# A change to a kernel

A Trainium2 kernel in raw Bass. Each change is traced through the code before it is run; then its result is given, and at the end why.

## The inputs

From the reference program:

~~~python
D_MODEL = 1024
BATCH = 1
SEQ = 512
DEPTH = 2
HEAD_DIM = 64
SCALE = HEAD_DIM ** -0.5
ROPE_THETA = 10000.0
NORM_EPS = 1e-5
BAND = 128
A_HEADS = 8
A_KV_HEADS = 2
A_GROUP = A_HEADS // A_KV_HEADS
CMP_BLOCK = 32
CMP_STRIDE = 16
CMP_HIDDEN = 256
SEL_BLOCK = 64
SEL_TOPK = 16
NSA_WINDOW = 512
NSA_QBLOCK = 64
N_BRANCH = 3
B_HEADS = 8
B_KV_HEADS = 2
B_GROUP = B_HEADS // B_KV_HEADS
B_WINDOW = 128
C_HEADS = 16
C_PATTERNS = ((128, 1), (512, 4), (2048, 16))
A_Q = A_HEADS * HEAD_DIM
A_KV = A_KV_HEADS * HEAD_DIM
A_GATES = A_HEADS * N_BRANCH
B_Q = B_HEADS * HEAD_DIM
B_KV = B_KV_HEADS * HEAD_DIM
EVEN_IN = A_Q + 6 * A_KV + A_GATES + B_Q + 2 * B_KV
EVEN_MIX = A_Q + B_Q
ODD_IN = 3 * C_HEADS * HEAD_DIM
ODD_MIX = C_HEADS * HEAD_DIM
FFN_HIDDEN = -(-8 * D_MODEL // (3 * 256)) * 256
N_EVEN = (DEPTH + 1) // 2
N_ODD = DEPTH // 2
N_EVEN_2 = (DEPTH + 1) // 2
N_ODD_2 = DEPTH // 2
EPS = 1e-6
NEG_INF = -1e30
Q_BLOCK = 128
FOX_WIDTH = D_MODEL // 2
FOX_HEAD_DIM = 64
def setup_inputs(seed=0):
    out = dict(first_inputs(seed))
    for name, value in second_inputs(seed + 1).items():
        if name != "x":
            out[name + "_2"] = value
    return out
def setup_inputs(seed=0):
    import zlib
    import numpy as np
    out = dict(_drawn_inputs(seed))
    spreads = {}
    factors = {'attn_norm': 3.366,
     'cmp_pe_k': 8.0,
     'cmp_pe_v': 5.282,
     'sinks': 5.37,
     'g_mix_post_2': 2.758,
     'g_cross_pre_2': 3.58,
     'g_cross_post_2': 3.038,
     'g_ffn_pre_2': 2.822,
     'g_ffn_post_2': 4.235,
     'c_conv_b_2': 4.156,
     'c_b_a_2': 54.064,
     'c_b_i_2': 23.384}
    for name, (base, spread) in spreads.items():
        noise = np.random.default_rng([zlib.crc32(name.encode()), seed]).standard_normal(out[name].shape)
        drawn = base * np.exp(spread * noise) if base else spread * noise
        out[name] = __import__('jax').numpy.asarray(drawn.astype(out[name].dtype))
    for name, factor in factors.items():
        out[name] = (out[name] * factor).astype(out[name].dtype)
    return out
~~~

## The kernel

This version passes the check below. Parts that the changes do not touch are left out, as marked.

~~~python
from contextlib import ExitStack
import numpy as np
import concourse.bass as bass
from concourse import mybir
P = 128
D = 1024
KT = D // P
T = 512
TB = T // P
MEM = 256
MB = MEM // P
FF = 2816
FJ = FF // P
# ... lines 14 to 19 left out
RING = 4
LEAD = RING - 1
CLASSIC = 2
# ... lines 23 to 32 left out
def feed_forward_parts(f):
    parts = [(f"gu{f}", 2 * CLASSIC)]
    for part, n in SEGMENTS.items():
        parts += [(f"pairs{f}{part}", 2 * (n - (CLASSIC if part == "a" else 0))), (f"dn{f}{part}", KT)]
# ... lines 37 to 108 left out
SUMS = ["in_e", "gu0", "qkv", "gu1", "final", "ab_in", "mem0", "ab_out", "xq0", "xo0", "gu2", "dn2",
# ... lines 110 to 112 left out
ADDS = {name: KT - 2 if name in ROWS else KT - 1 for name in SUMS}
class Seq:
# ... lines 115 to 121 left out
    def enter(self, i, first, per):
        self.i, self.per, self.base, self.before = i, per, first * per, self.n
    def leave(self, times):
        assert self.n - self.before == self.per, (self.n - self.before, self.per)
        self.n = self.before + times * self.per
# ... lines 127 to 129 left out
def two_stacks(nc, x_in, mem_in, weights, small_in, tables_in, rope_in, cmpmask_in, sel_dram, out):
# ... lines 131 to 133 left out
    with ctx:
# ... lines 135 to 155 left out
        tmpb = sb("tmpb", [P, 2, T])
# ... lines 157 to 174 left out
        hh = place("hh", [P, KT, T], 0, f32r)
# ... lines 176 to 262 left out
        silu_ready, prod_ready = sem("silu_ready"), sem("prod_ready")
        hh_ready, hl_ready = sem("hh_ready"), sem("hl_ready")
# ... lines 265 to 275 left out
        ev_copied, ev_added = sem("ev_copied"), sem("ev_added")
# ... lines 277 to 478 left out
        def _(pool):
# ... lines 480 to 483 left out
            def lows(a, b):
# ... lines 485 to 495 left out
                if whole:
                    before = head // RING - 1
                    with pool.Fori(before, before + whole) as i:
# ... lines 499 to 504 left out
            def sum_up(name):
                first = list(TOGETHER).index(name) * (KT - 1)
                before = sum(ADDS[n] for n in SUMS[:SUMS.index(name)])
                for m in range(1, KT - 1):
                    pool.wait_ge(sq_ready, first + m + 1)
                    if m > 1:
                        pool.wait_ge(acc_ready, before + m - 1)
# ... lines 512 to 526 left out
            def feed_forward_lows(f):
                for part in SEGMENTS:
                    quad_lows(f"pairs{f}{part}")
                    c0 = CHUNK0[f"dn{f}{part}"]
                    lows(c0, c0 + (LEAD if part == "c" else KT))
# ... lines 532 to 571 left out
        def _(pe):
# ... lines 573 to 918 left out
            def pair_products(name, combined=None):
                def body(pair, i):
# ... lines 921 to 941 left out
                    def bank_free(bank):
                        before = {"a": (2, "gate0"), "b": (1, "up0"), "c": (1, "up1")}[bank]
                        pe.wait_ge(ev_added, pair_at(6 * (g - before[0]) + ADDED[before[1]] + EV_FIRST, i, 6))
# ... lines 945 to 972 left out
            def segments(f):
                def combined(k):
                    pe.wait_ge(tl_ready, 4 * f + k + 1)
                for part, n in SEGMENTS.items():
                    pair_products(f"pairs{f}{part}", combined if part == "a" else None)
                    hl_s.n += n
                    def hidden_ready(k):
                        pe.wait_ge(hl_ready, hl_s.n - n + k + 1)
                    linear(f"dn{f}{part}", n, lambda m, k: (hh[:, k, :], hl[:, k, :]), ready=hidden_ready)
# ... lines 982 to 1045 left out
            def rec_bank_free(g):
                before = g - 4
                if before < BANK0["rec"]:
                    pe.wait_ge(evac_done, before + 1)
                    return
                what = [w for w in REC if REC_BANK[w] <= before][-1]
                if what[0] == "l":
                    pe.wait_ge(lru_sig, 4 * what[1] + before - REC_BANK[what] + 1)
# ... lines 1054 to 1080 left out
        class Shared:
            def __init__(self):
# ... lines 1083 to 1086 left out
                self.silu = Seq()
                self.prod = Seq()
                self.hh = Seq()
# ... lines 1090 to 1103 left out
        def _(act):
# ... lines 1105 to 1180 left out
                act.wait_ge(o_done, pairs)
                A(hi[:, 4 * g["half"]:4 * g["half"] + 4, tokens(g["t"])],
                  ps[:, g["bank"], :].rearrange("p (f q) -> p f q", f=4), ACT.Copy).then_inc(mixh_ready, 1)
            def exponential(steps, s0, s, a):
                n, slot = 2 * (s0 + s) + a, (s0 + s) % 4
                act.wait_ge(sm_done, n + 1)
                for i, sg in enumerate(steps[s]):
                    p = pr[:, n % 8, sg["exps"]]
                    last = A(p, p, ACT.Exp, scale=-1.0, bias=negm[:, slot, i, a:a + 1],
                             accum_out=den[:, slot, i, a:a + 1])
                last.then_inc(p_ready, 1)
            def value_tokens(name, dst, steps):
                c0, n_v = CHUNK0[name] + TILES[name], V_CHUNKS[name]
                for v in range(n_v):
                    high(c0 + v + LEAD)
                    s = v - (n_v - BEGUN)
                    if s >= 0:
                        exponential(steps, n_.pairs.n, s, 0)
                        exponential(steps, n_.pairs.n, s, 1)
                    if v % 4 < 3:
                        continue
                    for t in range(TB):
                        if t < TB - 1:
                            act.wait_ge(vtok_ps, n_.vtok.next())
                        else:
                            act.wait_ge(chunk_done, DONE[c0 + v])
                        A(dst[:, v - 3:v + 1, t, :], ps[:, 4 + t, :].rearrange("p (j c) -> p j c", j=4), ACT.Copy,
                          scale=stat[:, 2, t:t + 1]).then_inc(vtok_copied, 1)
            def attention(steps, hooks, hi=xh, begun=0):
                s0 = n_.pairs.n
                n_.pairs.n += len(steps)
                for s in range(begun, len(steps) + LAG):
                    def copy_turned():
                        n = 2 * (s0 + s - TURN) + 1
                        nk = width(steps[s - TURN])
                        act.wait_ge(pt_ready, n + 1)
                        if n >= 4:
                            act.wait_ge(o_done, (n - 3) // 2)
                        A(pt[:, n % 4, 0:nk], ps[:, PT_BANKS[1], 0:nk], ACT.Copy).then_inc(pt_copied[1], 1)
                    if s < len(steps):
                        exponential(steps, s0, s, 0)
                    if TURN <= s < len(steps) + TURN:
                        copy_turned()
                    if s < len(steps):
                        exponential(steps, s0, s, 1)
                    for sg in steps[s - LAG] if s >= LAG else []:
                        if sg["ends"]:
                            split_mix(sg["group"], hi, s0 + s - LAG + 1)
                    for hook in hooks.get(s, []):
                        hook()
            def exp_neg_abs(dst, src):
                act.wait_ge(act_in, n_.act_in.next())
                A(dst, src, ACT.Exp, scale=-1.0).then_inc(act_out, 1)
            def gain_part(k, gname):
                if k >= 2:
                    act.wait_ge(tf_ready, n_.tl.n + k - 1)
                A(x_f[:, k % 2], x[:, k, HALF:T], ACT.Copy, scale=gain(gname, k)).then_inc(xg_ready, 1)
            def combined_high(k):
                act.wait_ge(tf_ready, n_.tl.n + k + 1)
                A(t_hi[:, :, k], t_f[:, k % 2], ACT.Copy).then_inc(th_ready, 1)
                if k == 3:
                    n_.tl.n += 4
            def gate_up(f):
                name = f"gu{f}"
                c0, g0 = CHUNK0[name], BANK0[name]
                gname = f"ffn{f}" if f < 2 else f"ffn_pre{f - 2}"
                if name not in TOGETHER:
                    high(c0 + LEAD)
                combined_high(0)
                gain_part(2, gname)
                combined_high(1)
                gain_part(3, gname)
                if name in TOGETHER:
                    combined_high(2)
                    root_rows()
                    high(c0 + LEAD + 1)
                else:
                    root()
                    high(c0 + LEAD + 1)
                    combined_high(2)
# ... lines 1261 to 1268 stand in the diff
            def classic_high(j):
                act.wait_ge(prod_ready, n_.prod.next())
                A(hh[:, j, :], tmpb[:, j % 2], ACT.Copy).then_inc(hh_ready, 1)
# ... lines 1272 to 1278 stand in the diff
                    used = 6 * (g - 1) + ADDED["bca"[which]]
                    act.wait_ge(ev_added, pair_at(used + EV_FIRST, i, 6))
                    A(ev[:, which], ps[:, pair_banks(name, pair)["abc".index(bank)], 0:HALF],
                      ACT.Copy).then_inc(ev_copied, 1)
                def silu(pair, i):
                    g = PAIR0[name] + pair
                    act.wait_ge(ev_added, pair_at(6 * g + ADDED["gate0"] + EV_FIRST, i, 6))
                    A(gate_bank(pair), gate_bank(pair), ACT.Silu).then_inc(silu_ready, 1)
                def hidden_high(pair, i):
                    act.wait_ge(prod_ready, pair_at(done0 + pair + 1, i, 1))
                    j = j0 + pair
                    dst = hh[:, j, :] if i is None else \
                        hh[:, bass.ds(i * 2 + (j - 2), 1), :].rearrange("p a t -> p (a t)")
                    A(dst, gate_bank(pair), ACT.Copy).then_inc(hh_ready, 1)
                def body(pair, i):
                    last = pair == n - 1
                    def ahead(q):
                        if not last:
                            high_quad(name, pair + 1, q, i)
                        elif q % 2 == 1:
                            high(after + q // 2)
                    copy_part(pair, i, 0, 0, "a")
                    ahead(0)
# ... lines 1302 to 1309 stand in the diff
                        ahead(q)
                    if pair:
                        hidden_high(pair - 1, i)
                    elif part == "a":
                        classic_high(CLASSIC - 1)
                    for q in (5, 6):
                        ahead(q)
                    if last:
                        silu(pair, i)
                        hidden_high(pair, i)
                high_quad(name, 0, QUADS - 1)
                each_pair(act, name, body)
                n_.prod.n += n
            def feed_forward(f, last_part):
                for part in SEGMENTS:
                    pairs(f, part)
                    if part != "c":
                        for m in range(KT):
                            high(CHUNK0[f"dn{f}{part}"] + m + LEAD)
                last_part()
            def down(f, after):
                for m in range(KT):
                    high(CHUNK0[f"dn{f}c"] + m + LEAD)
                    act.wait_ge(evac_done, BANK0[f"dn{f}c"] + m + 1)
                    after(m)
            def squares_out(name, y, added=False):
                for m in range(KT):
                    high(CHUNK0[name] + m + LEAD)
                    if m == KT - 2:
                        load_root()
                    if added and m == KT - 1:
                        act.wait_ge(evac_done, BANK0[name] + m + 1)
                        square_row(y[:, m], m)
                    elif m < KT - 1:
                        act.wait_ge(evac_done, BANK0[name] + m + 1)
                        square_row(y[:, m], m).then_inc(xh_ready, 1)
                    else:
                        act.wait_ge(chunk_done, DONE[CHUNK0[name] + m])
                        square_row(ps[:, (BANK0[name] + m) % 4, :], m)
                root_rows()
            act.wait_ge(pool_set, 1)
            A(tmpb[:, 0, 0:1], ones[:, 0:1], ACT.Copy)
            act.wait_ge(small_in_sem, 16)
            for m in range(KT):
                act.wait_ge(x_in_sem[m // 2], 16)
                A(xh[:, m], x[:, m], ACT.Copy, scale=gain("attn0", m)).then_inc(xh_ready, 1)
                if m == 1:
                    for c in range(FIRST_TILES):
                        high(c)
            high(FIRST_TILES)
            for m in range(KT):
                if m >= 3:
                    act.wait_ge(acc_ready, m - 2)
                A(ps[:, FIRST_SUM, :] if m == 0 else tmpa[:, m % 2], x[:, m], ACT.Square).then_inc(first_sq, 1)
                if m == 2:
                    high(FIRST_TILES + 1)
            n_.acc.n += KT - 1
            def block_half(kv, h, s):
                zv = z_c[h * HD:(h + 1) * HD, kv].rearrange("p (c r s) -> p r c s", r=8, s=2)
                dst = blk[s * HD:(s + 1) * HD]
                A(dst[:, 0:8, h * 31:(h + 1) * 31], zv[:, :, 0:31, s], ACT.Copy)
                return A(dst[:, 8:16, h * 31:(h + 1) * 31], zv[:, :, 1:32, s], ACT.Copy)
            highs = FIRST_TILES + 2
            for m in range(TILES["in_e"]):
                g = BANK0["in_e"] + m
                while highs <= in_e_chunk(m) + LEAD:
                    high(highs)
                    highs += 1
                if m == 0:
                    root()
                    root_rows()
                    act.dma_start(cmask[:], cmpmask_in).then_inc(cmask_in, 16)
                if m in (9, 13):
                    kv = (m - 9) // 4
                    act.wait_ge(chunk_done, DONE[cmp_chunk(4 * kv + 3)])
                    A(hid_t[0:BLK, kv], ps[0:BLK, 4 + kv, 0:256], ACT.Silu).then_inc(cmp_act, 1)
                if m == 1:
                    act.wait_ge(evac_done, 1)
                    for h in range(2):
                        block_half(0, h, 0)
                        last = block_half(0, h, 1)
                    last.then_inc(blk_copied, 1)
                if 2 <= m < 13:
                    src = q_p0[:, m - 5] if 5 <= m < 9 else rot0[:, m % 2, 0]
                    swap_halves(rot0[:, m % 2, 1], src, g)
                if m == 3:
                    act.wait_ge(cmp_blk, 1)
                if 3 <= m < 7:
# ... lines 1398 to 1605 left out
        def _(dve):
# ... lines 1607 to 1707 left out
            def attention(steps, hooks, hi=xh, lo=None):
                s0 = n_.pairs.n
                n_.pairs.n += len(steps)
                for s in range(len(steps) + LAG):
# ... lines 1712 to 1735 left out
                    if 1 <= s <= len(steps):
                        dve.wait_ge(p_ready, 2 * (s0 + s))
                        before, n_segs = (slot - 1) % 4, len(steps[s - 1])
                        V.reciprocal(wgt[:, before, 0:n_segs], den[:, before, 0:n_segs]).then_inc(wgt_ready, 1)
# ... lines 1740 to 1744 left out
            def combine(k, gname):
                n = n_.tl.n + k
                dve.wait_ge(xg_ready, n + 1)
                if k >= 2:
                    dve.wait_ge(tl_ready, n - 1)
                t, lower, upper = t_f[:, k % 2], gain(gname, k), gain(gname, k + 4)
                first, second = slice(0, HALF), slice(HALF, T)
                n1 = mark(V.scalar_tensor_tensor(out=t[:, 0], in0=x[:, k, first], scalar=lower, in1=x_f[:, k % 2],
                                                 op0=ALU.mult, op1=ALU.subtract))
                V.scalar_tensor_tensor(out=t[:, 2], in0=x[:, k + 4, second], scalar=upper, in1=x_f[:, k % 2],
                                       op0=ALU.mult, op1=ALU.subtract)
                dve.wait_ge(dve_self, n1)
                link(V.scalar_tensor_tensor(out=t[:, 1], in0=x[:, k + 4, second], scalar=upper, in1=t[:, 0],
                                            op0=ALU.mult, op1=ALU.add))
                V.scalar_tensor_tensor(out=t[:, 3], in0=x[:, k + 4, first], scalar=upper, in1=t[:, 1],
                                       op0=ALU.mult, op1=ALU.subtract).then_inc(tf_ready, 1)
            def combined_low(k):
                dve.wait_ge(th_ready, n_.tl.n + k + 1)
                V.tensor_tensor(t_lo[:, :, k], t_f[:, k % 2], fp(t_hi)[:, :, k], ALU.subtract).then_inc(tl_ready, 1)
                if k == 3:
                    n_.tl.n += 4
            def sum_weights(name, pair, which, i=None):
                g, c = PAIR0[name] + pair, CHUNK0[name] + 2 * pair
                n = 4 * g
                if which == 3:
                    for a in (c, c + 1):
                        dve.wait_ge(w_in[a % RING], chunk_at(16 * (a // RING + 1), i, 16) - (0 if i is None else 16))
                if g and which in (3, 4):
                    dve.wait_ge(quad_lo, pair_at(4 * (g - 1) + which, i, 4))
                if which in (2, 5):
                    dve.wait_ge(sums_ready, pair_at(n + (1 if which == 2 else 3), i, 4))
                dst = SUM_OF[which]
                if which == 3:
                    ins = V.scalar_tensor_tensor(out=dst, in0=raw(name, pair, 1, 0), scalar=-1.0,
                                                 in1=raw(name, pair, 1, 1), op0=ALU.mult, op1=ALU.subtract)
                elif which == 4:
                    ins = V.tensor_tensor(dst, raw(name, pair, 0, 0), raw(name, pair, 1, 0), ALU.subtract)
                elif which == 2:
                    ins = V.scalar_tensor_tensor(out=dst, in0=SUM_OF[3], scalar=-1.0,
                                                 in1=raw(name, pair, 0, 0), op0=ALU.mult, op1=ALU.subtract)
                else:
                    ins = V.tensor_tensor(dst, raw(name, pair, 0, 1), SUM_OF[2], ALU.subtract)
                ins.then_inc(sums_ready, 1)
            def sums_of_first(name, which=(3, 4, 2, 5)):
                for q in which:
                    sum_weights(name, 0, q)
            def low_of_sum(name, pair, q, i=None):
                dve.wait_ge(hi_ready, pair_at(product_done(name, pair, q), i, QUADS))
                V.tensor_tensor(quad(w_lo, name, q), SUM_OF[q], quad(w_hi, name, q).bitcast(f32),
                                ALU.subtract).then_inc(quad_lo_sum, 1)
            def gate_up(f):
                name, first = f"gu{f}", f"pairs{f}a"
                c0, g0 = CHUNK0[name], BANK0[name]
                gname = f"ffn{f}" if f < 2 else f"ffn_pre{f - 2}"
                def evict(m):
                    dve.wait_ge(chunk_done, DONE[c0 + m])
                    scaled((tmpa if m % 2 else tmpb)[:, m // 2], ps[:, (g0 + m) % 4, :]).then_inc(evac_done, 1)
                def two_sums():
                    sums_of_first(first, (3, 4))
                combine(0, gname)
                combine(1, gname)
                combined_low(0)
                if f < 2:
                    inverse_rms(rstd, 1e-5, meanwhile=two_sums)
                    combine(2, gname)
                    combined_low(1)
                else:
                    combine(2, gname)
                    combined_low(1)
                    inverse_rms_kept(1e-6, meanwhile=two_sums)
                    evict(0)
                    evict(1)
                sums_of_first(first, (2, 5))
                if f < 2:
                    evict(0)
                combine(3, gname)
                if f < 2:
                    evict(1)
                low_of_sum(first, 0, 2)
                combined_low(2)
# ... lines 1825 to 1832 stand in the diff
                V.tensor_tensor(tmpb[:, j % 2], tmpa[:, j % 2], tmpb[:, j % 2], ALU.mult).then_inc(prod_ready, 1)
            def classic_low(j):
                dve.wait_ge(hh_ready, n_.hh.next())
                V.tensor_tensor(hl[:, j, :], tmpb[:, j % 2], fp(hh)[:, j, :], ALU.subtract).then_inc(hl_ready, 1)
# ... lines 1837 to 1843 stand in the diff
                    V.tensor_tensor(gate_bank(pair), gate_bank(pair), tmpb[:, pair % 2],
                                    ALU.mult).then_inc(prod_ready, 1)
                def hidden_low(pair, i):
                    dve.wait_ge(hh_ready, pair_at(hidden + pair + 1, i, 1))
                    j = j0 + pair
                    at = (lambda t: t[:, j, :]) if i is None else \
                        (lambda t: t[:, bass.ds(i * 2 + (j - 2), 1), :].rearrange("p a t -> p (a t)"))
                    V.tensor_tensor(at(hl), gate_bank(pair), at(fp(hh)), ALU.subtract).then_inc(hl_ready, 1)
                def body(pair, i):
                    last, g = pair == n - 1, PAIR0[name] + pair
                    a, b, c = (ps[:, bank, 0:HALF] for bank in pair_banks(name, pair))
                    up, gate = tmpb[:, pair % 2], gate_bank(pair)
                    def done(q):
                        dve.wait_ge(chunk_done, pair_at(product_done(name, pair, q), i, QUADS))
                    def ahead(which):
                        if not last:
                            sum_weights(name, pair + 1, which, i)
                    def low_ahead(q):
                        if not last:
                            low_of_sum(name, pair + 1, q, i)
                    def copied(which):
                        dve.wait_ge(ev_copied, pair_at(3 * g + which + 1, i, 3))
                    def added(what):
# ... lines 1867 to 1876 stand in the diff
                    done(4)
                    copied(2)
                    V.tensor_tensor(gate[:, second], a, ev[:, 2], ALU.add).then_inc(ev_added, 1)
                    if pair:
                        hidden_product(pair - 1, i)
                    elif part == "a":
                        classic_product(CLASSIC - 1)
                    low_ahead(2)
                    done(5)
                    copied(1)
                    V.tensor_tensor(c, c, ev[:, 1], ALU.add).then_inc(ev_added, 1)
                    added("a")
                    V.tensor_tensor(gate[:, second], gate[:, second], rstd[:, second], ALU.mult)
                    added("c")
                    V.tensor_tensor(up[:, second], c, rstd[:, second], ALU.mult).then_inc(ev_added, 1)
                    if pair:
                        hidden_low(pair - 1, i)
                    elif part == "a":
                        classic_low(CLASSIC - 1)
                    done(6)
                    V.tensor_tensor(gate[:, first], a, rstd[:, first], ALU.mult).then_inc(ev_added, 1)
                    low_ahead(5)
                    if last:
                        hidden_product(pair, i)
                        hidden_low(pair, i)
                if part != "a":
                    low_of_sum(name, 0, 2)
                    low_of_sum(name, 0, 5)
                each_pair(dve, name, body)
                n_.silu.n += n
                n_.hh.n += n
            def down_part(f, part, evac):
                for m in range(KT):
                    dve.wait_ge(chunk_done, DONE[CHUNK0[f"dn{f}{part}"] + m])
                    evac(m, ps[:, (BANK0[f"dn{f}{part}"] + m) % 4, :]).then_inc(evac_done, 1)
                    if m == 4:
                        sums_of_first(f"pairs{f}{chr(ord(part) + 1)}")
            def feed_forward(f, first, more):
                pairs(f, "a")
                down_part(f, "a", first)
                pairs(f, "b")
                down_part(f, "b", more)
                pairs(f, "c")
            def down(f, evac, then):
                for m in range(KT):
                    dve.wait_ge(chunk_done, DONE[CHUNK0[f"dn{f}c"] + m])
                    evac(m, ps[:, (BANK0[f"dn{f}c"] + m) % 4, :]).then_inc(evac_done, 1)
                    if m:
                        then(m - 1)
                then(KT - 1)
            def residual(m, bank):
                return V.tensor_tensor(x[:, m], bank, x[:, m], ALU.add)
            def residual_out(name, gname):
                for m, bank in tiles(name):
                    residual(m, bank).then_inc(evac_done, 1)
                    if m:
                        publish(m - 1, gname)
                publish(KT - 1, gname)
            dve.wait_ge(small_in_sem, 16)
            V.memset(stat[:], 1.0).then_inc(rows_set, 1)
            V.engine_nop().then_inc(ev_added, EV_FIRST)
            V.tensor_scalar(negsink[:], col("sink", 0, 8), -1.0, None, ALU.mult)
            def decay_rates():
                magnitude(lp[:, 0], col("lam", 0, 8)).then_inc(act_in, 1)
                dve.wait_ge(act_out, n_.act_out.next())
                log1p_of(lp[:, 1], lp[:, 0], lp[:, 2], lp[:, 3])
                link(V.tensor_scalar(lp[:, 0], col("lam", 0, 8), -1.0, 0.0, ALU.mult, ALU.max))
                link(V.tensor_tensor(lp[:, 0], lp[:, 0], lp[:, 2], ALU.add))
                V.tensor_scalar(c4[:], lp[:, 0], 4.0, None, ALU.mult)
                link(V.tensor_scalar(c8[:], lp[:, 0], -8.0, None, ALU.mult))
            def first_low(m):
                dve.wait_ge(xh_ready, n_.xh.next())
                V.scalar_tensor_tensor(out=xl[:, m], in0=x[:, m], scalar=gain("attn0", m), in1=fp(xh)[:, m],
                                       op0=ALU.mult, op1=ALU.subtract).then_inc(xl_ready, 1)
                n_.xl.next()
            for m in range(2):
                first_low(m)
            for c in range(FIRST_TILES):
                dve.wait_ge(hi_ready, c + 1)
                V.tensor_tensor(w_lo[:, c], w_raw[:, c], fp(w_hi)[:, c], ALU.subtract).then_inc(lo_ready, 1)
            for m in range(2, KT):
                first_low(m)
            for m in range(1, KT):
                dve.wait_ge(first_sq, m + 1)
                if m > 1:
                    dve.wait_ge(acc_ready, n_.acc.n)
                V.tensor_tensor(acc[:] if m == KT - 1 else ps[:, FIRST_SUM, :], ps[:, FIRST_SUM, :],
                                tmpa[:, m % 2], ALU.add).then_inc(acc_ready, 1)
                n_.acc.next()
            dve.wait_ge(const_in, CONST_DMAS * 16)
            pending = None
            for m in range(TILES["in_e"]):
                dve.wait_ge(chunk_done, DONE[in_e_chunk(m)])
                bank = ps[:, (BANK0["in_e"] + m) % 4, :]
                if m == 0:
                    inverse_rms(rstd, 1e-5)
                    V.memset(blk_h[:, :, :, 62:BLK].bitcast(f32), 0.0)
                    V.memset(blk_l[:, :, :, 62:BLK].bitcast(f32), 0.0)
                if m == 11:
                    V.memset(v_diag[:], 0.0)
                    link(V.memset(kc_t[:], 0.0))
                dst = (z_c[:, m] if m < 2 else rot0[:, m % 2, 0] if m < 5
# ... lines 1979 to 2359 left out
def _sel():
    s = np.zeros((P, 4, P), np.float32)
    for j in range(4):
        for b in range(2):
            for part in (0, 32):
                s[b * HD + part + 2 * j + b, j] = -1.0 / SCALE
# ... lines 2366 to 2383 left out
def _stream(v):
    e = v["w_in_e"][0]
    part = lambda n: (512 + 128 * n, 640 + 128 * n)
    pairs = lambda base: [(base + 64 * h, base + 64 * h + 64) for j in range(4) for h in (j, j + 4)]
    bq = 512 + 768 + 24
    in_e = _cols(e, part(0), part(1), part(2), part(4), (bq + 512, bq + 640), *pairs(0), *pairs(bq), (1280, 1304))
    values = _cols(e, part(3), part(5), (bq + 640, bq + 768)).reshape(KT, P, V0_COLS).transpose(1, 0, 2)
    ff = lambda w: w.reshape(D, 2, FJ, P)[:, ::-1].transpose(0, 2, 1, 3).reshape(D, 2 * FF)
# ... lines 2392 to 2467 left out
~~~

## The check

Each version is built for the chip and then run in the instruction-level simulator with its race detector on. The run must end, and the outputs must be finite and agree with the reference within bounds. A version can fail by a data race, a semaphore race, a deadlock, NaN or inf, wrong values, a read of memory that it has not written, or a refusal by the build. The simulator fills memory that was never written with NaN and refuses most reads of bytes that still belong to an earlier tile.

## Change 1, to the kernel above

~~~diff
--- before.py
+++ after.py
@@ -1261,8 +1261,6 @@
                 high(c0 + LEAD + 2)
                 combined_high(3)
                 high(c0 + LEAD + 3)
-                classic_silu(f, 0)
-                classic_high(0)
             def classic_silu(f, j):
                 act.wait_ge(evac_done, BANK0[f"gu{f}"] + 2 * j + 2)
                 A(tmpa[:, j % 2], tmpa[:, j % 2], ACT.Silu).then_inc(silu_ready, 1)
@@ -1272,7 +1270,7 @@
             def pairs(f, part):
                 name, after = f"pairs{f}{part}", CHUNK0[f"dn{f}{part}"]
                 n, j0 = PAIRS[name], CLASSIC if part == "a" else 0
-                done0 = n_.prod.n + (part == "a")
+                done0 = n_.prod.n + (CLASSIC if part == "a" else 0)
                 def copy_part(pair, i, which, q, bank):
                     g = PAIR0[name] + pair
                     act.wait_ge(chunk_done, pair_at(product_done(name, pair, q), i, QUADS))
@@ -1302,8 +1300,11 @@
                     if pair:
                         silu(pair - 1, i)
                     elif part == "a":
-                        classic_silu(f, CLASSIC - 1)
+                        for j in range(CLASSIC):
+                            classic_silu(f, j)
                     ahead(1)
+                    if pair == 0 and part == "a":
+                        classic_high(0)
                     copy_part(pair, i, 1, 2, "a")
                     copy_part(pair, i, 2, 3, "c")
                     for q in (2, 3, 4):
@@ -1825,8 +1826,6 @@
                 combined_low(3)
                 evict(2)
                 low_of_sum(first, 0, 5)
-                classic_product(0)
-                classic_low(0)
                 evict(3)
             def classic_product(j):
                 dve.wait_ge(silu_ready, n_.silu.next())
@@ -1837,7 +1836,8 @@
             def pairs(f, part):
                 name = f"pairs{f}{part}"
                 n, j0 = PAIRS[name], CLASSIC if part == "a" else 0
-                silus, hidden = n_.silu.n + (part == "a"), n_.hh.n + (part == "a")
+                before = CLASSIC if part == "a" else 0
+                silus, hidden = n_.silu.n + before, n_.hh.n + before
                 first, second = slice(0, HALF), slice(HALF, T)
                 def hidden_product(pair, i):
                     dve.wait_ge(silu_ready, pair_at(silus + pair + 1, i, 1))
@@ -1867,10 +1867,16 @@
                         dve.wait_ge(ev_added, pair_at(6 * g + ADDED[what] + EV_FIRST, i, 6))
                     ahead(3)
                     ahead(4)
+                    if pair == 0 and part == "a":
+                        classic_product(0)
                     done(1)
                     copied(0)
                     V.tensor_tensor(b, b, ev[:, 0], ALU.add).then_inc(ev_added, 1)
+                    if pair == 0 and part == "a":
+                        classic_low(0)
                     ahead(2)
+                    if pair == 0 and part == "a":
+                        dve.wait_ge(hl_ready, f * FJ + 1)
                     added("b")
                     V.tensor_tensor(up[:, first], b, rstd[:, first], ALU.mult).then_inc(ev_added, 1)
                     ahead(5)
~~~

### Trace

**Step 1. Hunks in order.**
- ACT `gate_up`: drops `classic_silu(f, 0)` and `classic_high(0)` (tmpa[:,0], tmpb[:,0], hh[:,0]; `silu_ready`, `hh_ready`; waits on `evac_done`, `prod_ready`).
- ACT `pairs`: `done0` becomes `n_.prod.n + 2` for part a.
- ACT `body`, pair 0 of part a: both silus after `ahead(0)`; `classic_high(0)` after `ahead(1)`.
- DVE `gate_up`: drops `classic_product(0)` and `classic_low(0)`; `evict(3)` moves up.
- DVE `pairs`: `silus` and `hidden` bases become +2 for part a.
- DVE `body`, pair 0 of part a: product 0 after `ahead(4)`, low 0 after the add into `b`, then a new `dve.wait_ge(hl_ready, f * FJ + 1)` before the write of `up[:, first]`.

**Step 2. Counts on ACT.** Let `n_.prod.n` be N at the start of part a. Before, `classic_high(0)` had already taken N+1 in `gate_up`, so the base was its count plus 1. Now nothing has been taken, and the base is N+2. In the body, `classic_high(0)` waits for N+1 and `classic_high(1)` for N+2. `hidden_high(0)` waits for `done0 + 0 + 1` = N+3. The products on DVE come in the order classic 0, classic 1, pair 0, so N+3 is pair 0's. At the end `n_.prod.n += n` gives N+2+n, the total as before. Parts b and c add 0. The numbers agree.

**Step 3. Counts on DVE.** With `n_.silu.n` = S and `n_.hh.n` = H, `classic_product(0)` waits for S+1, `classic_product(1)` for S+2, and `hidden_product(0)` for S+2+0+1 = S+3. ACT issues classic 0, classic 1, then pair 0 (`silu(pair - 1, i)` in pair 1), so S+3 fits. For hh, classic lows wait for H+1 and H+2, pair 0 for H+3. Does a loop trip execute the classic code again? The dynamic index `i * 2 + (j - 2)` and the branch `if pair: ... elif part == "a"` put pair 0 outside the dynamic trips; `each_pair` itself is left out, but `classic_product(CLASSIC - 1)` already sits in that same branch. A middle trip uses the bases S+2 and H+2 through `pair_at`; the last trip runs `hidden_product(pair, i)` and `hidden_low(pair, i)` against the same bases.

**Step 4. The new wait's number.** Is `f * FJ + 1` reachable, and is it the right increment? FJ is 2816/128 = 22. Each `f` increments `hl_ready` once per hidden tile: 2 classic lows plus the pairs, and `segments` advances `hl_s.n` by `n` per part. `feed_forward_parts` gives the parts `n` tiles, with 2 of part a's classic, so the tiles of one feed-forward are its FJ = 22. For f=0 the wait is for 1, for f=1 23, for f=3 67. In each case `classic_low(0)` of that `f` is the increment that reaches it, and it stands earlier in the DVE stream. The PE's `4 * f + k + 1` on `tl_ready` uses the same numbering. DVE therefore waits for its own earlier completion, which cannot block for ever.

**Step 5. tmpb[:,0], the buffer that pair 0 reuses.** Evict 0 writes `tmpb[:,0]` and evict 1 `tmpa[:,0]`. Now `up = tmpb[:, 0]` is written at `V.tensor_tensor(up[:, first], b, rstd[:, first], ...)`. Who can still be reading it?
- The ACT copy `A(hh[:, j, :], tmpb[:, j % 2], ...)` increments `hh_ready`, and `classic_low(0)` waits on that before it runs.
- `classic_low(0)` itself reads `tmpb[:,0]`; the new `hl_ready` wait holds the write until it has completed. The VectorE page of the Trainium skill says the drain between operations makes no same-engine read-after-write safe, so a semaphore is the sound link.

The write into `tmpb[:,0]` by the product is ordered too: `classic_silu(f, 0)` waits `evac_done` at BANK0+2, so evicts 0 and 1 are complete before `silu_ready`. The product's result reaches `classic_low(0)` through `prod_ready`, ACT, then `hh_ready`. For j=1, `classic_silu(f, 1)` waits BANK0+4, evict 3, and pair 1 is the first to use `tmpb[:,1]`.

**Step 6. Deadlock in pair 0.** ACT order: copy 0 (q 0), `ahead(0)`, silu 0, silu 1, `ahead(1)`, high 0, copy 1, copy 2, `ahead(2..4)`, high 1. DVE order: `ahead(3)`, `ahead(4)`, product 0, `done(1)`, `copied(0)`, add into `b`, low 0, `ahead(2)`, hl wait, up, `ahead(5)`, and later product 1.
- Product 0 needs silu 0, which needs copy 0 and `ahead(0)`. Copy 0 needs PE's q 0 and the preceding pair's `ev_added`. Silu 1 needs evict 3, which is issued before the body on DVE.
- High 0 needs product 0, which needs silu 0, earlier on ACT.
- Low 0 needs high 0, which stands behind `ahead(1)`. Would `ahead(1)` need something DVE issues after low 0? `sum_weights` makes only sums 2, 3, 4 and 5; sums 3 and 4 are already issued, and sums 2 and 5 come later. Quads 0 and 1 have no sum of their own. The body of `high_quad` is left out, so this rests on that reading.
- `ahead(2)` on ACT needs sum 2, which DVE issues after low 0; high 0 precedes that on ACT. `ahead(5)` likewise follows.
- `ahead(3)` on DVE waits `quad_lo` of pair 0, fed by pool from highs that ACT places before the body.

No cycle shows.

**Step 7. Dropped waits.** Did ACT's former `prod_ready` wait in `gate_up` shelter anything? `high_quad(name, 0, QUADS - 1)` and copy 0 can now run earlier. Copy 0 has its own `chunk_done` and `ev_added` waits. `high_quad(name, 0, QUADS - 1)` also opens parts b and c, where no classic wait precedes it. On DVE, `evict(3)` waits `chunk_done` by itself and writes `tmpa[:,1]`, which product 0 does not touch.

**Step 8. hh, hl and PE.** `hh[:,0]` and `hl[:,0]` are written later than before, so earlier readers are no worse off. PE reads them in `dn{f}a` under `hidden_ready(0)`, counted on `hl_ready`; low 0 is still the first increment and low 1 the second. Pair products do not read hh, so PE's q 0 and q 1 do not wait for the moved work. Operands are the same instructions with the same memories; `f`, `FJ` and `before` are all bound where used.

**Step 9. Weighing.** Counts, buffer reuse and ordering all close on printed lines. The riskiest new access is the write of `up[:, first]` over `tmpb[:,0]` soon after the classic reads; `dve.wait_ge(hl_ready, f * FJ + 1)`, with low 0's wait on `hh_ready`, closes it. What remains is the unseen inside of `high_quad` for q 0 and 1, where a dependence on sum 2 would deadlock, but nothing printed suggests it. The forecast is a pass.

Verdict before the run: it passes the check (chance of passing: 87 in 100).

### Result

The version passed the check. It also gave the right result on a Trainium2 chip.

## Why change 1 passed

A near version failed with a data race:

~~~text
RaceCondition: Single-core race (core 0)
WRITE(tmpb) without proper synchronization with prior op READ(tmpb) which is Activation instruction #311, but this WRITE is only synchronized with Activation instructions through #308.
Prior Instruction I-16551 : ACT Activation wait:S[prod_ready]>=1 out=[dt.float32r@hh_set:[[4096, 128], [1, 512]]] in=[dt.float32@tmpb_set:[[1024, 128], [1, 512]], 0, 1, 0] func=ActivationFunctionType.Copy  update:S[hh_ready]++1
[cut]
~~~

From that version to this one:

~~~diff
--- before.py
+++ after.py
@@ -1304,4 +1304,6 @@
                             classic_silu(f, j)
                     ahead(1)
+                    if pair == 0 and part == "a":
+                        classic_high(0)
                     copy_part(pair, i, 1, 2, "a")
                     copy_part(pair, i, 2, 3, "c")
@@ -1311,6 +1313,5 @@
                         hidden_high(pair - 1, i)
                     elif part == "a":
-                        for j in range(CLASSIC):
-                            classic_high(j)
+                        classic_high(CLASSIC - 1)
                     for q in (5, 6):
                         ahead(q)
@@ -1872,5 +1873,9 @@
                     copied(0)
                     V.tensor_tensor(b, b, ev[:, 0], ALU.add).then_inc(ev_added, 1)
+                    if pair == 0 and part == "a":
+                        classic_low(0)
                     ahead(2)
+                    if pair == 0 and part == "a":
+                        dve.wait_ge(hl_ready, f * FJ + 1)
                     added("b")
                     V.tensor_tensor(up[:, first], b, rstd[:, first], ALU.mult).then_inc(ev_added, 1)
@@ -1894,6 +1899,5 @@
                         hidden_low(pair - 1, i)
                     elif part == "a":
-                        for k in range(CLASSIC):
-                            classic_low(k)
+                        classic_low(CLASSIC - 1)
                     done(6)
                     V.tensor_tensor(gate[:, first], a, rstd[:, first], ALU.mult).then_inc(ev_added, 1)
~~~

The weakest place is `tmpb[:, 0]`. It holds classic tile 0's product, and pair 0 reuses it as `up`. ACT reads it in `classic_high(0)`, DVE reads it in `classic_low(0)`, and then `V.tensor_tensor(up[:, first], b, ...)` overwrites it.

Here `classic_low(0)` stands before that write. Its `dve.wait_ge(hh_ready, n_.hh.next())` orders the ACT read ahead of every later DVE instruction. The added `dve.wait_ge(hl_ready, f * FJ + 1)` makes DVE wait for its own low as well.

The near version placed both lows after the write of `up[:, second]`, so DVE had not yet waited on `hh_ready`. The message names the prior read: ACT #311, a Copy into hh from `tmpb` offset 0 that waits for `prod_ready>=1`. That is `classic_high(0)` of f = 0. DVE was synchronized with ACT only through #308. The writing instruction is cut off, but the count points to `up[:, second]`: if each `ahead` quad is one Activation, #308 is `ahead(2)`, on which DVE waits in `low_ahead(2)`, after `up[:, first]`. Before `up[:, first]` the printed waits reach ACT only as far as silu 0, more than three instructions ahead of #311.

The rule, from the message and code: a write needs a wait that covers the other engine's last read. By the code, the overwrite would also have come before `classic_low(0)` read the product.

Before the change, `classic_low(0)` ran inside `gate_up`, ahead of all pairs. A version with the early low but without the `hl_ready` wait is not run.

The trace in hindsight. The forecast was right. Step 5 decided it: it named the ACT copy and the DVE low as readers of `tmpb[:,0]`, and closed them with `hh_ready` and `hl_ready`. 

One support is misapplied. Step 5 cites the skill's warning on same-engine read-after-write, while low 0 followed by `up` is write-after-read, which that passage does not cover.

Recounted: 22 tiles per f give waits of 1, 23 and 67 for f = 0, 1 and 3; the classic bases are +2. Step 6 rested on the left-out `high_quad` body, and Step 4's 22 on the left-out `SEGMENTS`. The result settles the deadlock doubt over `ahead(1)`, in the simulator and on the chip.

To carry over. When work is moved past the point where its scratch buffer is reused, list every engine's last read of that buffer and check that the new writer's queue waits on each one before the overwrite.
